# A change to a kernel

A Trainium2 kernel in raw Bass. Each change is traced through the code before it is run; then its result is given, and at the end why.

## The inputs

From the reference program:

~~~python
D_MODEL = 1024
BATCH = 1
SEQ = 256
DEPTH = 2
N_A = DEPTH // 2
N_B = DEPTH - N_A
N_DENSE = (DEPTH + 1) // 2
N_MOE = DEPTH // 2
GLA_HEADS = 4
GLA_DK = D_MODEL // 2 // GLA_HEADS
GLA_DV = D_MODEL // GLA_HEADS
GLA_QK = GLA_HEADS * GLA_DK
GLA_V = GLA_HEADS * GLA_DV
GLA_GATE_RANK = 16
GLA_GATE_NORM = 16.0
GLA_CHUNK = 64
GLA_IN = 2 * GLA_QK + GLA_V + GLA_GATE_RANK + GLA_V
SB_HEADS = 8
SB_HEAD_DIM = D_MODEL // SB_HEADS
SB_BLOCK = 128
FFN_DIM = 2816
N_EXPERTS = 8
TOP_K = 2
EXPERT_DIM = 3584
RMS_EPS = 1e-6
DEPTH_2 = 1
HEAD_DIM = 64
A_HEADS = D_MODEL // 128
B_HEADS = D_MODEL // 256
C_HEADS = D_MODEL // 256
A_DIM = A_HEADS * HEAD_DIM
B_DIM = B_HEADS * HEAD_DIM
C_DIM = C_HEADS * HEAD_DIM
D_MIX = A_DIM + B_DIM + C_DIM
IN_SPLITS = (A_DIM, A_DIM, A_DIM, A_HEADS, 2 * B_DIM, B_DIM, B_HEADS, B_HEADS, B_DIM, C_DIM, C_DIM, C_DIM, C_DIM)
IN_WIDTH = 3 * A_DIM + A_HEADS + 4 * B_DIM + 2 * B_HEADS + 4 * C_DIM
Q_BLOCK = 128
MLSTM_CHUNK = 64
EPS = 1e-6
def setup_inputs(seed=0):
    out = dict(first_inputs(seed))
    for name, value in second_inputs(seed + 1).items():
        if name != "x":
            out[name + "_2"] = value
    return out
def setup_inputs(seed=0):
    import zlib
    import numpy as np
    out = dict(_drawn_inputs(seed))
    spreads = {}
    factors = {'norm_mix_g_2': 2.69,
     'a_q_g_2': 4.95,
     'a_k_g_2': 6.463,
     'out_g_2': 3.938,
     'norm_ffn_g_2': 4.613,
     'ffn_conv_b_2': 4.601}
    for name, (base, spread) in spreads.items():
        noise = np.random.default_rng([zlib.crc32(name.encode()), seed]).standard_normal(out[name].shape)
        drawn = base * np.exp(spread * noise) if base else spread * noise
        out[name] = __import__('jax').numpy.asarray(drawn.astype(out[name].dtype))
    for name, factor in factors.items():
        out[name] = (out[name] * factor).astype(out[name].dtype)
    return out
~~~

## The kernel

This version passes the check below. Parts that the changes do not touch are left out, as marked.

~~~python
def build(nc, IN, out):
    import concourse.bass as bass
    from concourse import mybir
    from contextlib import ExitStack
    F32, F32R, I32 = mybir.dt.float32, mybir.dt.float32r, mybir.dt.int32
    ACT, ALU, AX = mybir.ActivationFunctionType, mybir.AluOpType, mybir.AxisListType
    P = 128
    _, S, D = IN["x"].shape
    TT = S // P
    KD = D // P
    EPS = 1e-6
    NEG = -1e30
    F1 = IN["ffn_w_gate"].shape[2]
    F2 = IN["w_down_2"].shape[1]
    _, NE, _, FE = IN["moe_w_gate"].shape
# ... lines 16 to 25 left out
    EJ = 512
# ... lines 27 to 41 left out
    with ctx:
# ... lines 43 to 45 left out
        def sg(name):
            if name not in sems:
                sems[name] = ctx.enter_context(nc.semaphore(name))
            return sems[name]
# ... lines 50 to 55 left out
        xT = sb("xT", [P, KD, S])
        xTh = sb("xTh", [P, KD, S], F32R)
        xTl = sb("xTl", [P, KD, S], F32R)
        acth = sb("acth", [P, 2, 512], F32R)
        actl = sb("actl", [P, 2, 512], F32R)
        yh, yl = (a.rearrange("p a n -> p (a n)").rearrange("p (k s) -> p k s", s=S) for a in (acth, actl))
        xn = sb("xn", [P, TT, D])
# ... lines 63 to 74 left out
        c_eps, c_one, c_half = cst[:, 0:1], cst[:, 1:2], cst[:, 2:34]
# ... lines 76 to 80 left out
        ssq = sb("ssq", [P, 32])
        ms = sb("ms", [P, 32])
        rstd = sb("rstd", [P, 32])
# ... lines 84 to 105 left out
        for nm, n in names:
# ... lines 107 to 112 left out
        for nm, c0, n in (("aq_b", C_AQ, 4), ("ak_b", C_AK, 4), ("bqk_b", C_BQK, 4), ("cqf_b", C_CQ, 4)):
# ... lines 114 to 130 left out
        def turn(label, b=None):
# ... lines 132 to 136 left out
        def order(halves):
            return [(t, half) for half in range(2) for t in range(TT)] if halves else \
                   [(t, half) for t in range(TT) for half in range(2)]
# ... lines 140 to 157 left out
        for lab in ("glr", ("q", 0), ("gate", 0), ("gate", 1), ("q", 1), ("k", 0), ("k", 1)):
# ... lines 159 to 167 left out
        for lab, b in ((("v", 0, 0), 4), (("v", 0, 1), 5), (("S", 0), 6), (("S", 1), 7), ("S2", 0), (("v", 1, 0), 1),
                       (("o", 0, 0), 2), (("o", 1, 0), 3), (("v", 1, 1), 4), (("vec", 0), 5), (("vec", 1), 6), (("vec", 2), 7),
                       (("r", 0, 0), 0), (("o", 0, 1), 1), (("o", 1, 1), 5), (("r", 0, 1), 6), (("y", 0, 0), 7),
                       (("r", 1, 0), 0), (("y", 1, 0), 4), (("r", 1, 1), 6), (("wo", 0, 0), 2), (("wo", 0, 1), 3),
                       (("y", 0, 1), 7), (("wo", 1, 0), 0), (("y", 1, 1), 4), (("wo", 1, 1), 6)):
# ... lines 173 to 188 left out
        for lab, b in ((("stay", 0), 0), (("z", 6), 6), (("z", 7), 7)):
# ... lines 190 to 287 left out
        for nm, c0 in (("v", 2 * GQK), ("r", 2 * GQK + GV + GR)):
# ... lines 289 to 298 left out
        w2 = IN["w_in_2"][0]
# ... lines 300 to 314 left out
        for i, (parts, last, ph) in enumerate(pieces):
# ... lines 316 to 324 left out
        def released(eng, i):
            last = pieces[i][1]
            if last[0] == "down":
                eng.wait_ge(sg("down_done_" + last[1]), last[2])
# ... lines 329 to 347 left out
        class Lo(Split):
            def one(self, i):
# ... lines 350 to 352 left out
                V.tensor_tensor(wl[:, i % NW, :], raw[:, i % NR, :], wh[:, i % NW, :].bitcast(F32),
                                ALU.subtract).then_inc(lo_of[i][0], 1)
# ... lines 355 to 373 left out
        def pairs(eng, body, split=None):
# ... lines 375 to 383 left out
        for nm in ("Q", "K", "qd", "ki", "B", "E", "m64"):
# ... lines 385 to 405 left out
        skT = xT
        sqT = ar(SH * S).rearrange("p (h s) -> p h s", h=SH)
        xq = arena[:, ar_at[0]:ar_at[0] + KD * S].rearrange("p (k s) -> p k s", k=KD)
        sE, sT, sU = (ar(SH * 384).rearrange("p (h s) -> p h s", h=SH) for _ in range(3))
        sv = xn
# ... lines 411 to 428 left out
        xgh, xgl = xTh[:, :, 0:P], xTl[:, :, 0:P]
        eactTh, eactTl = xTh[:, :, P:S], xTl[:, :, P:S]
        esg = ar(2 * EJ).rearrange("p (a n) -> p a n", a=2)
        eact = ar(2 * EJ).rearrange("p (a n) -> p a n", a=2)
        junk = arena[:, ar_at[0] - D:ar_at[0]]
        assert 2 * EJ == D
        eyh, eyl = (a.rearrange("p a n -> p (a n)") for a in (acth, actl))
        fgain = ar(D)
# ... lines 437 to 441 left out
        for nm in ("Q", "K", "A", "E", "W", "qt", "kt"):
# ... lines 443 to 465 left out
        xn1 = xn.rearrange("p t d -> p (t d)")
        b_av, b_bv, b_ci, b_bo, b_cg = (xn1[:, a:a + n] for a, n in ((0, AD), (AD, BD), (AD + BD, BD),
                                                                     (D + AD, BD), (D + AD + BD, BD)))
        ci = xn1[:, D:D + TT * BD].rearrange("p (t n) -> p t n", t=TT)
        cS, ncS, iF, nM, mS, row1 = (xT[:, i, :] for i in range(6))
        o_all = xn
# ... lines 472 to 478 stand in the diff
        ov = out[0].rearrange("(t p) d -> p t d", p=P)
        @block.sync
        def _(sp):
            for t in range(TT):
                sp.dma_start(h[:, t, :], xv[:, t, :]).then_inc(sg(f"x_in{t}"), 16)
            def load(i):
                parts, _, ph = pieces[i]
                n0 = 0
                for part in parts:
                    k, n = part.shape[1], part.shape[2]
                    sp.dma_start(of(raw, i, k)[:, :, n0:n0 + n], part).then_inc(raw_in[ph][i % NR], 16)
                    n0 += n
            def load_expert(c, e):
# ... lines 492 to 494 left out
                if kind == "d":
                    r0 = j * EJ + k * (EJ // 2)
                    src = IN["moe_w_down"][0].rearrange("e f n -> (e f) n")[bass.ds(ee * FE + r0, EJ // 2), :]
                    src = kpn(src)
                else:
                    src = IN["moe_w_gate" if kind == "g" else "moe_w_up"][0, bass.ds(ee, 1), k * (D // 2):(k + 1) * (D // 2),
                                                                          j * EJ:(j + 1) * EJ]
                    src = src.rearrange("a (k p) n -> p (a k) n", p=P)
                sp.dma_start(to.rearrange("p (k n) -> p k n", k=src.shape[1]), src).then_inc(arrived, 16)
# ... lines 504 to 514 left out
            for i, nm in enumerate(("a_q_g_2", "a_k_g_2")):
# ... lines 516 to 518 left out
            for i, (c0, n) in enumerate(((C_AF, AH), (C_BI, BH), (C_BF, BH))):
# ... lines 520 to 524 left out
            for i in range(NR, N_PRE):
                split_done(sp, i - NR)
                load(i)
                if i == pos["f1", 2, "g"]:
                    sp.dma_start(wrt[:, :, :], kpn(IN["moe_w_router"][0])).then_inc(sg("rt_in"), 16)
                    sp.wait_ge(sg("ws_zero"), 1)
                    for j, (c0, n) in enumerate(((C_AF, AH), (C_BI, BH), (C_BF, BH))):
                        for half in range(2):
                            d0 = 64 * half + WS0[j]
                            sp.dma_start(ws[:, :, d0:d0 + n], kpn(w2[:, c0:c0 + n]),
# ... lines 535 to 538 left out
            for hp in range(SH // 2):
                see(sp, ("so", hp))
# ... lines 541 to 562 left out
            for t in range(TT):
                for half in range(2):
                    gone(sp, ("f2", "acc", t, half))
# ... lines 566 to 568 left out
        def _(pool):
# ... lines 570 to 575 left out
            G(V.memset(cst[:, 0:1], EPS))
            G(V.memset(cst[:, 1:2], 1.0))
            G(V.memset(c_half, -0.5), "const")
            turn_of = [0]
            def rsqrt(c0, n):
# ... lines 581 to 600 stand in the diff
            G(V.affine_select(out=tri, in_=tri, compare_op=ALU.is_ge, fill=0.0, base=0, pattern=[[1, P]],
                              channel_multiplier=-1))
            G(V.memset(g["att"], 0.0), "masks")
            G(V.memset(lmask[:, :, :], 0.0))
            for i, mh in enumerate(LEVELS[1:-1]):
# ... lines 606 to 616 left out
            def grow(pre, T):
                for i, mh in enumerate(LEVELS[1:]):
# ... lines 619 to 647 left out
                              pattern=[[1, NE], [-1, NE]], channel_multiplier=0), "masks2")
            G(V.memset(ws[:, :, :], 0.0), "ws_zero")
# ... lines 650 to 667 stand in the diff
            pool.wait_ge(sg("hl_A"), 1)
# ... lines 669 to 675 left out
                    G(V.tensor_tensor(bc[:, b, k:S], bc[:, b, k:S], m["mt"][:, k:S], ALU.add), "b_pre")
# ... lines 677 to 684 stand in the diff
            V = nc.scalar
            hi = Hi(act, lambda i: True)
            def split_x(blocks, src=xT, written=None, to=xTh):
                for i, (lab, ix) in enumerate(blocks):
                    if written is None:
                        gone(act, lab)
                    else:
                        act.wait_ge(sg(written), i + 1)
                    A(V.activation(to[ix], src[ix], ACT.Copy), "xh_ready")
            def norm(before, after=None):
                for t in range(TT):
                    if after is not None:
                        act.wait_ge(sg(after), t + 1)
                    for lab in before(t):
                        gone(act, lab)
                    A(V.activation(xn[:, t, :], h[:, t, :], ACT.Square, accum_out=ssq[:, t:t + 1]), "ssq_ready")
            def exps(pre, T, between):
                for i, mh in enumerate(LEVELS[1:] + [P]):
# ... lines 703 to 715 left out
            norm(arrived)
            hi.upto(0)
            split_x(quarters("n0"))
            hi.upto(3)
            def query(b):
                A(V.activation(g["Q"][:, b * 512:(b + 1) * 512], see(act, ("q", b))[:, :], ACT.Copy, scale=GDK ** -0.5),
# ... lines 722 to 728 left out
            A(V.activation(g["ki"], g["ki"], ACT.Exp, scale=-1.0))
# ... lines 730 to 732 left out
            A(V.activation(g["qd"], g["B"], ACT.Exp, scale=1.0 / GATE_NORM), "gl_exp")
            A(V.activation(g["ki"], g["B"], ACT.Exp, scale=-1.0 / GATE_NORM), "gl_exp")
            key(0)
            act.wait_ge(sg("gl_ends"), 3)
            A(V.activation(ends, ends, ACT.Exp, scale=1.0 / GATE_NORM), "gl_exp")
# ... lines 738 to 746 left out
            def squares(t, hp):
                o = see(act, ("o", t, hp))
                for i in range(2):
                    k = hp * GH + 2 * t + i
                    A(V.activation(xn[:, t, (2 * hp + i) * GDV:(2 * hp + i + 1) * GDV], o[:, i * GDV:(i + 1) * GDV],
# ... lines 752 to 769 left out
            def ffn(f, conv):
                for j in range(NJ1):
                    hi.upto(pos[f, j, "g"] + NW - 1)
                    gp = see(act, (f, j, "g"))
                    if conv:
                        def last_tap(i, ps):
                            for b in range(2):
                                k = i * (F2 // P) + 2 * j + b
                                A(V.activation(f_cu[:, j % 2, (2 * i + b) * S:(2 * i + b + 1) * S], ps[:, b * S:(b + 1) * S],
                                               ACT.Identity, scale=col("tap2", k), bias=col("conv_b", k)), "conv0")
                        if j >= 2:
                            act.wait_ge(sg("act_" + f), j - 1)
                        last_tap(0, gp)
                        hi.upto(min(pos[f, j, "g"] + NW, len(pieces) - 1))
                        gone(act, (f, j, "g"))
                        A(V.activation(f_sg[:, j % 2, :], f_cu[:, j % 2, 0:512], ACT.Silu), "silu_" + f)
                        last_tap(1, see(act, (f, j, "u")))
                    else:
                        if j >= 2:
                            act.wait_ge(sg("act_" + f), j - 1)
                        A(V.activation(f_sg[:, j % 2, :], gp[:, :], ACT.Silu), frees=(f, j, "g"))
                    hi.upto(min(pos[f, j, "g"] + NW, len(pieces) - 1))
                    act.wait_ge(sg("act_" + f), j + 1)
                    A(V.activation(acth[:, j % 2, :], f_act[:, j % 2, :], ACT.Copy), "acth_" + f)
                hi.upto(min(pos[f, NJ1 - 1, "d"] + NW - 1, len(pieces) - 1))
# ... lines 795 to 838 left out
            def moe_hi(at, c):
                s = (M0 + c) % NW
                src, arrived = moe_raw(c)
# ... lines 842 to 844 left out
                V.activation(wh[:, s, :], src, ACT.Copy).then_inc(sg("hi_moe"), 1)
# ... lines 846 to 856 left out
            act.dma_start(fgain, IN["final_norm"].rearrange("(a d) -> a d", a=1).to_broadcast([P, D])).then_inc(sg("fg_in"), 16)
# ... lines 858 to 863 left out
            def experts(at, more_follow):
                for i in range(2):
# ... lines 866 to 870 left out
                    for q, (kind, j, k) in enumerate(uorder):
# ... lines 872 to 882 left out
                        if kind == "d" and j == NEJ - 1:
# ... lines 884 to 888 left out
                            V.activation(eyh[:, k * 512:(k + 1) * 512], bank[5 + k][:, :], ACT.Copy,
                                         scale=ghot).then_inc(sg("moe_yh"), 1)
# ... lines 891 to 923 left out
            def ahead(i):
# ... lines 925 to 927 left out
                if i == 4:
                    act.wait_ge(sg("row_abs"), 1)
                    A(V.activation(cS[0:72, :], cS[0:72, :], ACT.Exp, scale=-1.0))
                    A(V.activation(mS[0:72, :], mS[0:72, :], ACT.Exp, scale=-1.0))
            exps("hl", m, ahead)
# ... lines 933 to 938 left out
            for i in range(4):
                A(V.activation(rs[:, i * 512:(i + 1) * 512], see(act, ("qkss", i))[:, :], ACT.Ln, scale=1.0 / HD, bias=c_eps),
                  frees=("qkss", i))
            for i in range(2):
                A(V.activation(rs[:, i * 4 * S:(i + 1) * 4 * S], rs[:, i * 4 * S:(i + 1) * 4 * S], ACT.Exp, scale=-0.5), "qk_rstd")
# ... lines 944 to 954 left out
            for hd in range(AH):
                if hd + 1 < AH:
                    probs(hd + 1)
                if hd == 2:
                    hi.upto(pos[("w2", 1), 1])
# ... lines 960 to 964 left out
            A(V.activation(osq[:, TT * AD:TT * (AD + BD)].rearrange("p (t n) -> p t n", t=TT), o_all[:, :, AD + BD:D], ACT.Square),
              "o_sq")
            mt = see(act, "mT")[:, :].rearrange("p (a t r) -> p a t r", a=2, t=TT)
            A(V.activation(em.rearrange("p (t h) -> p t h", t=TT), mt[:, 0, :, 0:BH], ACT.Exp, scale=-1.0))
# ... lines 969 to 974 left out
            split_x(quarters("yy", True)[0:2])
            act.wait_ge(sg("o_lstm"), 1)
            A(V.activation(osq[:, TT * (AD + BD):TT * D].rearrange("p (t n) -> p t n", t=TT), o_all[:, :, AD:AD + BD], ACT.Square),
              "o_sq")
            split_x(quarters("yy", True)[2:4])
            hi.upto(pos[("w2", 1), 1] + 2)
            norm(lambda t: [("w2", 0, t), ("w2", 1, t)])
            split_x(quarters("n5"))
            hi.upto(pos[("w2", 1), 1] + NW)
            ffn("f2", True)
        @block.vector
        def _(dve):
            C = Order(dve, "dve_order")
# ... lines 988 to 1034 stand in the diff
            def evac(n, dsts, gain=None, parts=order(False), written=None):
                for t, half in parts:
                        ps = see(dve, (n, t, half))[:, :].rearrange("p (k s) -> p k s", k=4)
                        for i, (dst, nm, r0) in enumerate(dsts):
                            gains = cols(nm, r0 + 4 * half, 4) if gain is None else gain(half)
                            ins = V.tensor_tensor(dst[:, 4 * half:4 * half + 4, t * P:(t + 1) * P], ps,
                                                  gains.unsqueeze(2).to_broadcast([P, 4, P]), ALU.mult)
                            if written is not None:
                                C(ins, written)
                            elif i == len(dsts) - 1:
                                C(ins, frees=(n, t, half))
                            else:
                                C(ins)
# ... lines 1048 to 1053 left out
            def levels(pre, T, cross, between):
# ... lines 1055 to 1062 left out
                for i, mh in enumerate(LEVELS):
# ... lines 1064 to 1067 left out
                    if mh == P // 2:
# ... lines 1069 to 1071 left out
                        continue
# ... lines 1073 to 1084 left out
                return a.unsqueeze(len(shape) - 1).to_broadcast(shape)
            dve.wait_ge(sg("const"), 2)
# ... lines 1087 to 1093 stand in the diff
            for b in range(2):
# ... lines 1095 to 1100 left out
            C(V.scalar_tensor_tensor(g["qd"], g["qd"], 0.0, g["ki"], ALU.min, ALU.subtract))
# ... lines 1102 to 1104 left out
            C(V.tensor_tensor(E4, B4[:, :, :, GC - 1:GC].to_broadcast([P, GH, S // GC, GC]), B4, ALU.subtract), "gl_ends")
# ... lines 1106 to 1134 left out
            def head_means(hp):
                cs = slice(hp * GH, (hp + 1) * GH)
                dve.wait_ge(sg("gssq_ready"), GH * (hp + 1))
                C(V.tensor_scalar(ms[:, cs], ssq[:, cs], 1.0 / GDV, EPS, ALU.mult, ALU.add), "ms_ready")
# ... lines 1139 to 1144 left out
            def gated(t, hp):
                gone(dve, ("r", hp, t))
                o = see(dve, ("o", t, hp))
                for i in range(2):
                    cs = slice((2 * hp + i) * GDV, (2 * hp + i + 1) * GDV)
                    k = hp * GH + 2 * t + i
                    ins = V.scalar_tensor_tensor(xn[:, t, cs], o[:, i * GDV:(i + 1) * GDV], rstd[:, k:k + 1],
# ... lines 1152 to 1156 left out
            def two_gains(half):
                return cols("gla_head_norm", 0, 4)
            root()
            gated(0, 0)
            lo.upto(pos[("wo", 0), 0])
            evac("y", [(xT, "gla_head_norm", 0)], two_gains, order(True)[0:1])
# ... lines 1163 to 1176 stand in the diff
                    lo.upto(pos[f, j, "g"] + NW - 1)
                    if conv:
                        for i in range(2):
                            ps = see(dve, (f, j, "gu"[i]))
                            dve.wait_ge(sg("conv0"), 4 * j + 2 * (i + 1))
                            for b in range(2):
                                k = i * (F2 // P) + 2 * j + b
                                cu = f_cu[:, j % 2, (2 * i + b) * S:(2 * i + b + 1) * S]
                                x = ps[:, b * S:(b + 1) * S]
                                C(V.scalar_tensor_tensor(cu[:, 1:S], x[:, 0:S - 1], col("tap01", NF2 + k), cu[:, 1:S],
                                                         ALU.mult, ALU.add))
                                ins = V.scalar_tensor_tensor(cu[:, 2:S], x[:, 0:S - 2], col("tap01", k), cu[:, 2:S],
                                                             ALU.mult, ALU.add)
                                if b == 1:
                                    C(ins, frees=(f, j, "gu"[i]))
                                else:
                                    C(ins)
                            if i == 0:
                                lo.upto(min(pos[f, j, "g"] + NW, len(pieces) - 1))
                        dve.wait_ge(sg("silu_" + f), j + 1)
                        lhs, rhs = f_sg[:, j % 2, :], f_cu[:, j % 2, 512:1024]
                    else:
                        gone(dve, (f, j, "g"))
                        lhs, rhs = f_sg[:, j % 2, :], see(dve, (f, j, "u"))[:, :]
                    if j >= 2:
                        dve.wait_ge(sg("down_done_" + f), j - 1)
                    ins = V.tensor_tensor(f_act[:, j % 2, :], lhs, rhs, ALU.mult)
                    C(ins, "act_" + f)
                    if not conv:
                        tick(frees=(f, j, "u"))
                    lo.upto(min(pos[f, j, "g"] + NW, len(pieces) - 1))
                    dve.wait_ge(sg("acth_" + f), j + 1)
                    C(V.tensor_tensor(actl[:, j % 2, :], f_act[:, j % 2, :], acth[:, j % 2, :].bitcast(F32), ALU.subtract),
                      "actl_" + f)
                lo.upto(min(pos[f, NJ1 - 1, "d"] + 2, len(pieces) - 1))
                def last(t):
                    for half in range(2):
                        hs = h[:, t, half * 512:(half + 1) * 512]
                        C(V.tensor_tensor(hs, hs, see(dve, (f, "acc", t, half))[:, :], ALU.add), frees=(f, "acc", t, half))
                return last
            last = ffn("f1", False)
# ... lines 1218 to 1224 stand in the diff
                return a.rearrange("p (a s) -> p a s", a=3)[:, 0::2, :]
# ... lines 1226 to 1228 left out
            for hd in range(SH):
                dve.wait_ge(sg("sb_ln"), hd // 2 + 1)
                z = see(dve, ("z", hd))[:, 0:384]
                C(V.scalar_tensor_tensor(sU[:, hd, :], z, 0.0, sE[:, hd, :], ALU.min, ALU.subtract))
# ... lines 1233 to 1238 left out
            for hp in range(SH // 2):
# ... lines 1240 to 1246 stand in the diff
                dve.wait_ge(sg("hi_moe"), at(PC, c + 1))
                V.tensor_tensor(wl[:, s, :], moe_raw(c)[0], wh[:, s, :].bitcast(F32), ALU.subtract).then_inc(lo_moe, 1)
            def at_first(a, b):
                return b
            last = add_h("swo", lambda: [moe_lo_one(at_first, c) for c in range(2)])
            norm("n3", [(xT, "ffn_norm", KD)], last, True)
# ... lines 1253 to 1264 left out
            C(V.tensor_tensor(ex, lg, bcast(mx, [P, TT, NE]), ALU.subtract), "rt_max")
# ... lines 1266 to 1281 left out
            def xg_lo(half, value):
                hs = slice(4 * half, 4 * half + 4)
                dve.wait_ge(sg("moe_xh"), value)
                V.tensor_tensor(xgl[:, hs, :], xg[:, hs, :], xgh[:, hs, :].bitcast(F32), ALU.subtract).then_inc(sg("moe_xl"), 1)
            onehot(0, 1)
            C(V.tensor_reduce(cmax[0:1, 0:1], see(dve, "cnt")[0:1, 0:NE], AX.X, ALU.max), frees="cnt")
            C(V.tensor_scalar(cmax[0:1, 1:2], cmax[0:1, 0:1], P + 0.5, float(NPAIR), ALU.is_gt, ALU.mult))
# ... lines 1289 to 1306 left out
            def experts(at, more_follow):
                for i in range(2):
                    def actT_lo(j):
# ... lines 1310 to 1312 left out
                        V.tensor_tensor(eactTl[:, ks, :], bank[4][:, :].rearrange("p (k s) -> p k s", k=4),
                                        eactTh[:, ks, :].bitcast(F32), ALU.subtract).then_inc(sg("moe_actTl"), 1)
# ... lines 1315 to 1339 left out
                    for half in range(2):
                        hs = slice(half * 512, (half + 1) * 512)
                        dve.wait_ge(sg("moe_yh"), at(4, 2 * i + half + 1))
                        V.scalar_tensor_tensor(eyl[:, hs], bank[5 + half][:, :], ghot, eyh[:, hs].bitcast(F32),
                                               ALU.mult, ALU.subtract).then_inc(sg("moe_yl"), 1)
# ... lines 1345 to 1358 left out
            def both_means(t):
                a, b = slice(2 * t, 2 * t + 1), slice(2 * t + 1, 2 * t + 2)
                dve.wait_ge(sg("ssq_ready"), ssqs[0] + 2 * (t + 1))
                C(V.tensor_scalar(ms[:, a], ssq[:, a], 1.0 / D, EPS, ALU.mult, ALU.add))
                C(V.tensor_scalar(ms[:, b], ssq[:, b], 1.0 / D, None, ALU.mult))
                C(V.scalar_tensor_tensor(ms[:, b], ms[:, a], EPS, ms[:, b], ALU.mult, ALU.add), "ms_ready")
            def scale_both(t):
                root()
                C(V.tensor_scalar(xn[:, t, :], xn[:, t, :], rstd[:, 2 * t + 1:2 * t + 2], None, ALU.mult), "xn_ready")
# ... lines 1368 to 1371 left out
            tile_first("n4", [(xT, "norm_mix_g_2", 0)], lambda: scale_both(1))
# ... lines 1373 to 1394 left out
            C(V.scalar_tensor_tensor(m["A"], m["E"], 0.0, m["qt"], ALU.min, ALU.subtract))
# ... lines 1396 to 1405 left out
            C(V.tensor_tensor(m["A"], m["A"], m["W"], ALU.add), "hl_A")
# ... lines 1407 to 1442 left out
            C(V.scalar_tensor_tensor(cS[rw, :], ncS[rw, :], 0.0, cS[rw, :], ALU.min, ALU.subtract))
            C(V.scalar_tensor_tensor(mS[rw, :], nM[rw, :], 0.0, mS[rw, :], ALU.min, ALU.subtract))
# ... lines 1445 to 1448 left out
            C(V.tensor_tensor(iF[rw, :], iF[rw, :], nM[rw, :], ALU.subtract))
# ... lines 1450 to 1477 left out
            def mean_squares(c0, a, n):
                C(V.tensor_reduce(ssq[:, c0:c0 + TT * n], a.rearrange("p (g n) -> p g n", n=HD), AX.X, ALU.add))
            def scaled(a, c0, n):
                o4 = a.rearrange("p t (g n) -> p t g n", n=HD)
                C(V.tensor_tensor(o4, o4, rstd[:, c0:c0 + TT * n].rearrange("p (t g) -> p t g", t=TT).unsqueeze(3)
                                  .to_broadcast([P, TT, n, HD]), ALU.mult))
            o_b, o_c = o_all[:, :, AD:AD + BD], o_all[:, :, AD + BD:D]
# ... lines 1485 to 1488 left out
            C(V.tensor_scalar(ms[:, 0:24], ssq[:, 0:24], 1.0 / HD, EPS, ALU.mult, ALU.add), "ms_ready")
# ... lines 1490 to 1500 left out
                C(V.scalar_tensor_tensor(sS[:, hd % 3, :], p1, HD ** -0.5, Dm[:, hd % 2, :], ALU.mult, ALU.mult), frees=("P1", hd))
# ... lines 1502 to 1508 stand in the diff
                dn = den[:, t * BH:(t + 1) * BH]
# ... lines 1510 to 1517 left out
            mean_squares(24, osq[:, TT * (AD + BD):TT * D], BH)
            C(V.tensor_scalar(ms[:, 24:32], ssq[:, 24:32], 1.0 / HD, EPS, ALU.mult, ALU.add), "ms_ready")
            root()
# ... lines 1521 to 1529 stand in the diff
                last(t)
        @block.tensor
        def _(pe):
            T = nc.tensor
            def take(label):
                b, n = turns[label]
# ... lines 1536 to 1538 left out
            def done(ins, label):
                ins.then_inc(full[turns[label][0]], 1)
            n_xn = [0]
            def transposes(n, ready, parts=order(False)):
                for t, half in parts:
                    ready(t, half)
                    ps = take((n, t, half))
                    for k in range(4):
                        kk = 4 * half + k
                        ins = T.transpose(ps[:, k * P:(k + 1) * P], xn[:, t, kk * P:(kk + 1) * P], ident[:, :])
                    done(ins, (n, t, half))
            def x_done(n, tiles=range(TT)):
# ... lines 1551 to 1567 stand in the diff
                transposes(n, lambda t, half: pe.wait_ge(sg("xn_ready"), n0 + t + 1))
            def mm3(o, xh, xl, yh, yl, first, last):
# ... lines 1570 to 1576 stand in the diff
                for j in range(2):
# ... lines 1578 to 1584 stand in the diff
            def tm(nm, tiles=range(TT)):
                for t in tiles:
                    ts = slice(t * P, (t + 1) * P)
                    ps = take(nm + (t,))
                    for half in range(2):
# ... lines 1590 to 1592 left out
                        for k in range(4):
                            kk = 4 * half + k
                            ins = mm3(ps[:, :], xTh[:, kk, ts], xTl[:, kk, ts], h_[:, k, :], l_[:, k, :],
                                      kk == 0, kk == KD - 1)
                    done(ins, nm + (t,))
            def out_proj(nm, between={}):
                def part(c, t, half):
                    lab, i = (nm, c, t), pos[(nm, c), half]
                    ps = take(lab) if half == 0 else bank[turns[lab][0]]
# ... lines 1602 to 1604 left out
                    xh, xl = (yh, yl) if nm == "wo" and half == 0 else (xTh, xTl)
                    for k in range(4):
                        kk = 4 * half + k
                        ins = mm3(ps[:, :], xh[:, kk, ts], xl[:, kk, ts], h_[:, k, :], l_[:, k, :], kk == 0, kk == KD - 1)
# ... lines 1609 to 1615 stand in the diff
                        if t == TT - 1:
# ... lines 1617 to 1624 stand in the diff
                ent = [[(h_, st) for h_ in range(4)] for st in range(2)] if heads else \
                      [[(2 * b + hf, st) for st in range(2) for b in range(2)] for hf in range(2)]
# ... lines 1627 to 1631 left out
                for i, mh in enumerate(LEVELS):
                    between(i)
                    if i == 0:
                        first()
                    else:
                        pe.wait_ge(sg(pre + "_qk"), 2 * i)
                    for gg in range(2):
                        ps = take((pre, mh, gg))
                        for e, (hd, st) in enumerate(ent[gg]):
# ... lines 1641 to 1647 left out
                for gg in range(1 if heads else 2):
                    ps = take((pre, P, gg))
                    hds = range(4) if heads else [2 * b + gg for b in range(2)]
                    for e, hd in enumerate(hds):
# ... lines 1652 to 1660 left out
            done(T.transpose(take(("vec", "early"))[:, 0:V_EARLY], vrow[0:V_EARLY, 0, :], ident[0:V_EARLY, 0:V_EARLY]),
                 ("vec", "early"))
            norm("n0")
            x_done("n0")
            pe.wait_ge(sg("glr_in"), 32)
            ps = take("glr")
# ... lines 1667 to 1674 stand in the diff
                for j in range(2):
# ... lines 1676 to 1678 left out
            fm(("q", 1))
            for b in range(2):
                fm(("k", b))
# ... lines 1682 to 1727 left out
            transposes("y", y_in, order(True)[0:1])
            tm(("r", 1), [0])
            transposes("y", y_in, order(True)[1:2])
# ... lines 1731 to 1738 stand in the diff
                    split_done(pe, i)
                    h_, l_ = of(wh, i, 2), of(wl, i, 2)
                    for t in range(TT):
                        for half in range(2):
                            lab = (f, "acc", t, half)
                            ps = take(lab) if j == 0 else bank[turns[lab][0]]
                            hs = slice(half * 512, (half + 1) * 512)
                            for b in range(2):
                                ts = slice(b * S + t * P, b * S + (t + 1) * P)
                                ins = mm3(ps[:, :], acth[:, j % 2, ts], actl[:, j % 2, ts], h_[:, b, hs], l_[:, b, hs],
                                          j == 0 and b == 0, j == NJ1 - 1 and b == 1)
                            if j == NJ1 - 1:
                                done(ins, lab)
# ... lines 1752 to 1772 stand in the diff
                ps = take(("z", hd))
                T.matmul(ps[:, 0:S], skT[:, hd, 0:P], sqT[:, hd, :], start=True, stop=True)
                done(T.matmul(ps[:, S:384], skT[:, hd, P:S], sqT[:, hd, P:S], start=True, stop=True), ("z", hd))
            def sums(hd):
# ... lines 1777 to 1780 left out
                T.matmul(ps[:, P:S], nafter[:, :], sT[:, hd, P:S], start=False, stop=False)
# ... lines 1782 to 1788 stand in the diff
            pe.wait_ge(sg("masks2"), 1)
# ... lines 1790 to 1798 left out
            for hp in range(SH // 2):
                ps = take(("so", hp))
# ... lines 1801 to 1807 left out
                done(ins, ("so", hp))
            out_proj("swo")
            norm("n3")
            pe.wait_ge(sg("rt_in"), 16)
            ps = take("lg")
            for t in range(TT):
                x_done("n3", [t])
                for k in range(KD):
                    ins = T.matmul(ps[:, t * NE:(t + 1) * NE], xT[:, k, t * P:(t + 1) * P], wrt[:, k, :],
# ... lines 1817 to 1828 left out
            def gather(half, b):
                for k in range(4):
                    kk = 4 * half + k
                    for t in range(TT):
                        ins = T.matmul(b[:, k * P:(k + 1) * P], xn[:, t, kk * P:(kk + 1) * P], oh[:, t, :],
# ... lines 1834 to 1931 left out
                experts(lambda a, b: again * a + ((NPAIR - 2) * a + b), True)
# ... lines 1933 to 1941 stand in the diff
            def rows():
                pe.wait_ge(sg("ws_in"), 96)
                for i, nm in enumerate(("cf", "bi", "bf")):
                    ps = take(nm)
                    for k in range(KD):
                        ins = T.matmul(ps[0:72, 0:S], ws[:, k, WS0[i]:WS0[i] + 72], xT[:, k, :], start=(k == 0), stop=(k == KD - 1))
                    done(ins, nm)
            def project(i):
                for nm in hl_pieces.get(i, []):
# ... lines 1951 to 1954 left out
                    else:
                        fm(nm)
# ... lines 1957 to 2012 left out
            for a, row in enumerate((mS, iF)):
# ... lines 2014 to 2043 left out
            for hd in range(BH):
# ... lines 2045 to 2047 left out
                if hd == BH - 2:
# ... lines 2049 to 2056 stand in the diff
    from concourse import mybir
    from concourse.bass_utils import run_bass_kernel_spmd
    nc = bacc.Bacc("TRN2", target_bir_lowering=False, num_devices=1)
    arrays, aps = {}, {}
    for name, a in inputs.items():
# ... lines 2062 to 2069 left out
~~~

## The check

Each version is built for the chip and then run in the instruction-level simulator with its race detector on. The run must end, and the outputs must be finite and agree with the reference within bounds. A version can fail by a data race, a semaphore race, a deadlock, NaN or inf, wrong values, a read of memory that it has not written, or a refusal by the build. The simulator fills memory that was never written with NaN and refuses most reads of bytes that still belong to an earlier tile. The race detector takes semaphore waits and drains, with what follows from them, as order. Queue order serves between TensorE's matmuls and transposes, except in the row-tile case below; on another engine it does not order a compute instruction's write after an earlier compute instruction's read, whatever the distance. It also counts as data races, when nothing orders them, two engines on one PSUM bank and 32-partition quadrant, reads included; two matmuls from different row tiles of one tiling mode into one bank and quadrant; and two Pool instructions in which different Q7 cores both read or both write the same 16 partitions, the cores being counted from each operand's start partition. A wait on an engine's compute instruction covers its earlier compute instructions. Most reads of SBUF or PSUM bytes last written under another tensor's name are refused, padding included.

## Change 1, to the kernel above

~~~diff
--- before.py
+++ after.py
@@ -472,7 +472,14 @@
         def quarters(n, halves=False):
             return [((n, t, half), (slice(None), slice(4 * half, 4 * half + 4), slice(t * P, (t + 1) * P)))
                     for t, half in order(halves)]
-        X_HALF = 2
+        XL = {"n0": "PPDD", "y": "DDDD", "n1": "DDDD", "n2": "DDDD", "q2": "PPDD", "so": "DDPP", "n4": "DDDD", "yy": "DDDD",
+              "n5": "DDDD"}
+        xl_at, n_xl = {}, {"P": 0, "D": 0}
+        for nm, who in XL.items():
+            for i, w in enumerate(who):
+                n_xl[w] += 1
+                xl_at[nm, i] = (sg("xl_pool" if w == "P" else "xl_ready"), n_xl[w])
+        xh_at = {(nm, i): 4 * x + i + 1 for x, nm in enumerate(XL) for i in range(4)}
         head_pairs = [(("so", hp), (slice(None), slice(2 * hp, 2 * hp + 2), slice(None))) for hp in range(SH // 2)]
         block = ctx.enter_context(nc.Block())
         xv = IN["x"][0].rearrange("(t p) d -> p t d", p=P)
@@ -581,20 +588,19 @@
                 turn_of[0] += 1
                 pool.wait_ge(sg("ms_ready"), turn_of[0])
                 G(V.tensor_tensor(rstd[:, c0:c0 + n], ms[:, c0:c0 + n], c_half[:, 0:n], ALU.pow), "rstd_ready")
-            def norm(blocks=None, last=False):
+            n_sq = [0]
+            def norm():
                 for t in range(TT):
-                    rsqrt(t, 1)
-                if blocks is not None:
-                    split_x(blocks, last=last)
-            n_x = [0]
-            def split_x(blocks, src=xT, last=False):
+                    n_sq[0] += 1
+                    pool.wait_ge(sg("ssq_ready"), n_sq[0])
+                    G(V.scalar_tensor_tensor(rstd[:, t:t + 1], ssq[:, t:t + 1], D * EPS, c_half[:, 0:1], ALU.add, ALU.pow), "rstd_ready")
+            def split_x(nm, blocks, src=xT):
                 for i, (lab, ix) in enumerate(blocks):
-                    n_x[0] += 1
-                    if (i >= X_HALF) == last:
-                        pool.wait_ge(sg("xh_ready"), n_x[0])
+                    if XL[nm][i] == "P":
+                        pool.wait_ge(sg("xh_ready"), xh_at[nm, i])
                         G(V.tensor_tensor(xTl[ix], src[ix], xTh[ix].bitcast(F32), ALU.subtract), "xl_pool")
             norm()
-            split_x(quarters("n0"))
+            split_x("n0", quarters("n0"))
             G(V.memset(g["m64"], 1.0))
             G(V.memset(g["m64"].rearrange("p (c s) -> p c s", s=GC)[:, :, 0:1], 0.0), "scan_mask")
             G(V.memset(tri, 1.0))
@@ -650,18 +656,16 @@
             for hp in range(2):
                 rsqrt(hp * GH, GH)
             lo.upto(pos[("wo", 1), 1])
-            split_x(quarters("y", True), last=True)
-            norm(quarters("n1"))
+            norm()
             pool.wait_ge(sg("act_f1"), NJ1)
             G(V.memset(nones, -1.0), "nones")
-            norm(quarters("n2"), True)
-            split_x(quarters("n2"), xq)
-            split_x(head_pairs, last=True)
+            norm()
+            split_x("q2", quarters("n2"), xq)
+            split_x("so", head_pairs)
             norm()
             pool.wait_ge(sg("more_ready"), 1)
             for t in range(TT):
                 rsqrt(2 * t, 2)
-            split_x(quarters("n4"), last=True)
             pool.wait_ge(sg("xn_ready"), 5 * TT)
             G(V.memset(m["kt"], 0.0))
             G(V.memset(bv[:, :, :, 64:65], 1.0), "mix_zero")
@@ -677,8 +681,8 @@
             lo.upto(pos[("w2", 1), 1])
             rsqrt(0, 24)
             rsqrt(24, 8)
-            split_x(quarters("yy", True), last=True)
-            norm(quarters("n5"))
+            n_sq[0] += 2 * TT
+            norm()
         @block.scalar
         def _(act):
             A = Order(act, "act_order")
@@ -988,47 +992,47 @@
             V = nc.vector
             ssqs = [0]
             lo = Lo(dve, lambda i: i not in by_pool)
-            def split_x(blocks, src=xT, first=False, hi_lo=(xTh, xTl)):
-                for i, (lab, ix) in enumerate(blocks):
-                    n_x[0] += 1
-                    if (i < X_HALF) != first:
-                        continue
-                    dve.wait_ge(sg("xh_ready"), n_x[0])
-                    C(V.tensor_tensor(hi_lo[1][ix], src[ix], hi_lo[0][ix].bitcast(F32), ALU.subtract), "xl_ready")
-            n_x = [0]
-            def mean_square(t, k):
-                dve.wait_ge(sg("ssq_ready"), k)
-                C(V.tensor_scalar(ms[:, t:t + 1], ssq[:, t:t + 1], 1.0 / D, EPS, ALU.mult, ALU.add), "ms_ready")
+            def split_x(nm, blocks, some=range(4), src=xT, hi_lo=(xTh, xTl)):
+                for i in some:
+                    if XL[nm][i] == "D":
+                        ix = blocks[i][1]
+                        dve.wait_ge(sg("xh_ready"), xh_at[nm, i])
+                        C(V.tensor_tensor(hi_lo[1][ix], src[ix], hi_lo[0][ix].bitcast(F32), ALU.subtract), "xl_ready")
             def root():
                 rst[0] += 1
                 dve.wait_ge(sg("rstd_ready"), rst[0])
             def norm(n, dsts, add=lambda t: None, ahead=False, written=None, early=True):
-                k = ssqs[0] = ssqs[0] + TT
+                ssqs[0] += TT
                 def scale(t):
                     root()
-                    C(V.tensor_scalar(xn[:, t, :], h[:, t, :], rstd[:, t:t + 1], None, ALU.mult), "xn_ready")
+                    C(V.tensor_scalar(xn[:, t, :], h[:, t, :], rstd[:, t:t + 1], float(D) ** 0.5, ALU.mult, ALU.mult), "xn_ready")
                 add(0)
-                mean_square(0, k - 1)
                 if early:
                     scale(0)
                     add(1)
                 else:
                     add(1)
                     scale(0)
-                if early and not ahead:
-                    evac(n, dsts, None, order(False)[0:2])
-                mean_square(1, k)
                 if ahead:
                     tile_first(n, dsts, lambda: scale(1), written, n != "n3")
-                else:
-                    scale(1)
-                    evac(n, dsts, None, order(False)[2 if early else 0:4])
+                    return
+                if early:
+                    evac(n, dsts, None, order(False)[0:2])
+                if early and n != "n0":
+                    split_x(n, quarters(n), [0])
+                scale(1)
+                if early and n != "n0":
+                    split_x(n, quarters(n), [1])
+                evac(n, dsts, None, order(False)[2 if early else 0:4])
+                split_x(n, quarters(n), [2, 3])
             def tile_first(n, dsts, between, written=None, split=True):
                 evac(n, dsts, None, order(False)[0:2], written)
                 between()
                 if split:
-                    split_x(quarters(n), first=True)
+                    split_x(n, quarters(n), [0, 1])
                 evac(n, dsts, None, order(False)[2:4], written)
+                if split:
+                    split_x(n, quarters(n), [2, 3])
             rst = [0]
             def tick(name=None, frees=None):
                 C(V.tensor_copy(scr[:, :], c_one), name, frees)
@@ -1087,7 +1091,6 @@
             def first_vectors():
                 C(V.tensor_copy(vT[:, 0, 0:V_EARLY], see(dve, ("vec", "early"))[:, 0:V_EARLY]), frees=("vec", "early"))
             norm("n0", [(xT, "attn_norm", 0)], lambda t: first_vectors() if t == 0 else None, early=False)
-            split_x(quarters("n0"))
             lo.upto(0)
             C(V.tensor_copy(glrT, see(dve, "glr")[0:GR, 0:S]), frees="glr")
             lo.upto(1)
@@ -1163,14 +1166,16 @@
             gated(1, 0)
             lo.upto(pos[("wo", 1), 0])
             evac("y", [(xT, "gla_head_norm", 0)], two_gains, order(True)[1:2])
-            split_x(quarters("y", True), first=True, hi_lo=(yh, yl))
+            split_x("y", quarters("y", True), [0, 1], hi_lo=(yh, yl))
             root()
             gated(0, 1)
             gated(1, 1)
-            evac("y", [(xT, "gla_head_norm", 0)], two_gains, order(True)[2:4])
+            evac("y", [(xT, "gla_head_norm", 0)], two_gains, order(True)[2:3])
+            split_x("y", quarters("y", True), [2])
+            evac("y", [(xT, "gla_head_norm", 0)], two_gains, order(True)[3:4])
+            split_x("y", quarters("y", True), [3])
             last = add_h("wo", lambda: lo.upto(pos[("wo", 1), 1] + 2))
             norm("n1", [(xT, "ffn_norm", 0)], last)
-            split_x(quarters("n1"))
             lo.upto(pos[("wo", 1), 1] + NW)
             def ffn(f, conv):
                 for j in range(NJ1):
@@ -1218,7 +1223,7 @@
             norm("n2", [(xT, "kv_norm", 0)], last, True, "kv_x", False)
             evac("n2", [(xq, "attn_norm", KD)])
             lo.upto(pos["sq", 1])
-            split_x(quarters("n2"), xq)
+            split_x("q2", quarters("n2"), src=xq)
             lo.upto(pos["sq", 2] + NW)
             dve.wait_ge(sg("masks2"), 1)
             def two(a):
@@ -1240,7 +1245,7 @@
                 C(V.tensor_copy(xT[:, 2 * hp:2 * hp + 2, :].rearrange("p k s -> p (k s)"), see(dve, ("so", hp))[:, :]),
                   frees=("so", hp))
                 if hp == 1:
-                    split_x(head_pairs, first=True)
+                    split_x("so", head_pairs)
             lo.upto(pos["sq", 3] + NW)
             def moe_lo_one(at, c):
                 s = (M0 + c) % NW
@@ -1502,7 +1507,7 @@
             evac("yy", [(xT, "out_g_2", 0)], None, order(True)[0:2])
             scaled(o_c, 16, CH)
             C(V.tensor_tensor(o_c, o_c, cg, ALU.mult))
-            split_x(quarters("yy", True), first=True)
+            split_x("yy", quarters("yy", True), [0, 1])
             gone(dve, "mT")
             for t in range(TT):
                 ps = see(dve, ("bo", t))[:, 0:BH * 65].rearrange("p (h n) -> p h n", h=BH)
@@ -1521,9 +1526,9 @@
             scaled(o_b, 24, BH)
             C(V.tensor_tensor(o_b, o_b, bog, ALU.mult), "o_done")
             evac("yy", [(xT, "out_g_2", 0)], None, order(True)[2:4])
+            split_x("yy", quarters("yy", True), [2, 3])
             last = add_h("w2", lambda: lo.upto(pos[("w2", 1), 1] + 2))
             norm("n5", [(xT, "norm_ffn_g_2", 0)], last)
-            split_x(quarters("n5"))
             lo.upto(pos[("w2", 1), 1] + NW)
             last = ffn("f2", True)
             for t in range(TT):
@@ -1551,17 +1556,9 @@
                 for t in tiles:
                     for half in range(2):
                         gone(pe, (n, t, half))
-            def x_split():
-                n_x[0] += 1
-                pe.wait_ge(sg("xl_pool"), X_HALF * n_x[0] - 1)
-                pe.wait_ge(sg("xl_ready"), X_HALF * n_x[0] - 1)
-            def x_first():
-                n_x[0] += 1
-                pe.wait_ge(sg("xl_ready"), X_HALF * n_x[0])
-            def x_rest():
-                pe.wait_ge(sg("xl_pool"), X_HALF * n_x[0])
-                pe.wait_ge(sg("xl_ready"), X_HALF * n_x[0])
-            n_x = [0]
+            def x_low(nm, some):
+                for i in some:
+                    pe.wait_ge(*xl_at[nm, i])
             def norm(n):
                 n0 = n_xn[0]
                 n_xn[0] += TT
@@ -1570,7 +1567,7 @@
                 T.matmul(o, xh, yh, start=first, stop=False)
                 T.matmul(o, xh, yl, start=False, stop=False)
                 return T.matmul(o, xl, yh, start=False, stop=last)
-            def fm(label, fresh=False):
+            def fm(label, fresh=None):
                 ps, i = take(label), pos[label]
                 split_done(pe, i)
                 h_, l_ = of(wh, i, KD), of(wl, i, KD)
@@ -1578,7 +1575,7 @@
                     js = slice(j * P, (j + 1) * P)
                     for k in range(KD):
                         if fresh and j == 0 and k == KD // 2:
-                            x_rest()
+                            x_low(fresh, (1, 3))
                         ins = mm3(ps[:, j * S:(j + 1) * S], h_[:, k, js], l_[:, k, js], xTh[:, k, :], xTl[:, k, :],
                                   k == 0, k == KD - 1)
                 done(ins, label)
@@ -1609,7 +1606,8 @@
                     if half:
                         done(ins, lab)
                     return ins
-                x_first()
+                x = {"wo": "y", "swo": "so", "w2": "yy"}[nm]
+                x_low(x, (0, 1))
                 for c in range(2):
                     for t in range(TT):
                         ins = part(c, t, 0)
@@ -1617,8 +1615,8 @@
                             ins.then_inc(sg("down_done_" + nm), 1)
                         if TT * c + t in between:
                             between[TT * c + t]()
-                x_rest()
                 for t in range(TT):
+                    x_low(x, (2 + t,) if nm != "swo" else (2, 3))
                     for c in range(2):
                         part(c, t, 1)
             def levels(pre, T_, heads, between, first):
@@ -1667,8 +1665,8 @@
             for k in range(KD):
                 ins = T.matmul(ps[0:GR, 0:S], wglr[:, k, :], xT[:, k, :], start=(k == 0), stop=(k == KD - 1))
             done(ins, "glr")
-            x_split()
-            fm(("q", 0), True)
+            x_low("n0", (0, 2))
+            fm(("q", 0), "n0")
             gone(pe, "glr")
             for b in range(2):
                 ps = take(("gate", b))
@@ -1731,8 +1729,8 @@
             tm(("r", 1), [1])
             out_proj("wo", {1: lambda: transposes("y", y_in, order(True)[2:3]), 2: lambda: transposes("y", y_in, order(True)[3:4])})
             norm("n1")
-            x_split()
-            def ffn(f):
+            x_low("n1", (0, 2))
+            def ffn(f, x):
                 def down(j):
                     pe.wait_ge(sg("actl_" + f), j + 1)
                     i = pos[f, j, "d"]
@@ -1752,21 +1750,21 @@
                     if j < NJ1 - 1:
                         ins.then_inc(sg("down_done_" + f), 1)
                 for j in range(NJ1):
-                    fm((f, j, "g"), j == 0)
+                    fm((f, j, "g"), None if j else x)
                     fm((f, j, "u"))
                     if j:
                         down(j - 1)
                 down(NJ1 - 1)
-            ffn("f1")
+            ffn("f1", "n1")
             norm("n2")
-            x_first()
+            x_low("n2", (0, 1))
             tm(("sv", 0), [0])
-            x_rest()
+            x_low("n2", (2, 3))
             tm(("sv", 0), [1])
             for b in range(4):
                 fm(("sk", b))
             tm(("sv", 1))
-            x_split()
+            x_low("q2", (0, 2))
             def scores(hd):
                 gone(pe, ("sk", hd // 2))
                 gone(pe, ("sq", hd // 2))
@@ -1782,7 +1780,7 @@
                 T.matmul(ps[:, P:S], nones, sT[:, hd, S:384], start=False, stop=False)
                 done(T.matmul(ps[:, S:384], nafter[:, :], sT[:, hd, S:384], start=False, stop=True), ("stay", hd))
             for b in range(4):
-                fm(("sq", b), b == 0)
+                fm(("sq", b), None if b else "q2")
                 if b:
                     for hd in (2 * b - 2, 2 * b - 1):
                         scores(hd)
@@ -1933,9 +1931,9 @@
             experts(lambda a, b: more * a + ((NPAIR - 1) * a + b), False)
             pe.wait_ge(sg("moe_h"), more * 8 + (8 * NPAIR + 1))
             norm("n4")
-            x_first()
+            x_low("n4", (0, 1))
             tm(("cig",), [0])
-            x_rest()
+            x_low("n4", (2, 3))
             tm(("cig",), [1])
             for b in range(2):
                 fm(("cqf", b))
@@ -2049,8 +2047,8 @@
                     transposes("yy", lambda t, half: pe.wait_ge(sg("o_a"), 1), order(True)[0:2])
             out_proj("w2", {2: lambda: transposes("yy", lambda t, half: pe.wait_ge(sg("o_done"), 1), order(True)[2:4])})
             norm("n5")
-            x_split()
-            ffn("f2")
+            x_low("n5", (0, 2))
+            ffn("f2", "n5")
 def kernel(**inputs):
     import numpy as np
     import concourse.bacc as bacc
~~~

### Trace

1. The hunks in order.
   - `X_HALF` becomes a table `XL`, with `xl_at` and `xh_at` giving absolute wait values.
   - Pool `norm` reads `ssq` on `ssq_ready` and writes `rstd`. `split_x` follows the table.
   - The Pool calls for y, n1, n2, n4, yy and n5 go. `n_sq[0] += 2 * TT` is added.
   - Vector drops `mean_square`, scales by `float(D) ** 0.5` and takes more low parts into `xTl`.
   - `tile_first` splits four blocks, and the y and yy splits move.
   - TensorE gets `x_low`, a `fresh` that names a norm, and finer waits in `out_proj`.

2. Are the `xl_ready` and `xl_pool` numbers in emission order? The table gives D: n0 1-2, y 3-6, n1 7-10, n2 11-14, q2 15-16, so 17-18, n4 19-22, yy 23-26, n5 27-30. P: n0 1-2, q2 3-4, so 5-6.
   - Vector emits n0 [2,3] at the end of `norm`.
   - It emits y as [0,1], [2], [3], and n1 as [0], [1], [2,3].
   - It emits n2 in `tile_first` before q2, then so, n4, yy and n5.
   - n3 has `split` False, so `XL["n3"]` is never looked up.
   - Pool emits n0, q2, so. The orders agree.

3. Is `xh_at` in step with ScalarE's `xh_ready`? Each name gets four values: n0 1-4, y 5-8, q2 17-20, n5 33-36. The old counters gave the same numbers, with one count per block over the same nine names; the `n_x` in each old split counted all four blocks. ScalarE's side does not change.

4. Do the blocks cover what TensorE reads?
   - `order(False)` gives 0=(t0,h0), 1=(t0,h1), 2=(t1,h0), 3=(t1,h1). `fm` with k<4 reads half 0 of both tiles, so `(0, 2)`; at k=4 it waits for `(1, 3)`.
   - `tm` on tile 0 takes `(0, 1)`.
   - In y and yy, `order(True)` gives 2=(t0,h1), 3=(t1,h1), and `(2 + t,)` matches tile t.
   - For swo the blocks are head pairs over all of S; k 0-3 are pairs 0 and 1, and the rest waits for `(2, 3)`.
   - The high part follows, because each low part waits for its own `xh_at`.
   - For n0, `xl_pool` 1 and `xl_ready` 1 bring xh 1 and 3.

5. Is the arithmetic of the new norm right? The old factor was (ssq/D + EPS)^-0.5. The new one is (ssq + D*EPS)^-0.5 times sqrt(D), which is the same value. With D=1024 the factor is 32 and the constant is 0.001024. The scaling takes a `[P, 1]` fp32 pointer and an immediate, and `mult` and `mult` act in turn.

6. Is `scalar_tensor_tensor` legal on Pool with `add` and `pow`? All operands are SBUF fp32 `[P, 1]`, so the PSUM prohibition is not touched. `pow` against `c_half` already runs there in `tensor_tensor`. The Trainium skill does not say that this opcode is barred on Pool. This stays a small risk of a refused build.

7. Do the counters of the mean squares close?
   - Pool waits for `ssq_ready` 1,2 (n0), 3,4 (n1), 5,6 (n2) and 7,8 (n3).
   - `both_means` waits for `ssqs[0] + 2 * (t + 1)` = 10 and 12, so the final double norm adds four.
   - `n_sq` goes from 8 to 12 and n5 waits for 13 and 14.
   - `ms_ready` is now raised by `head_means` (2), `both_means` (2) and the two mixer ones. `turn_of` moves only in `rsqrt`, also 2+2+2.
   - `rstd_ready` remains one per `root()`.

8. Removing `mean_square` takes away an order: Pool used to be held behind Vector by `ms_ready`. Can Pool write `rstd[:, 0]` while Vector still reads the old value?
   - For n1 the readers are the `gated` calls. ScalarE's Square of `h` waits through `gone` for the wo release that Vector's add raises after all of `gated`. Pool follows ScalarE.
   - For n2 the f1 adds come after both `scale` calls of n1.
   - For n5 the w2 adds come after the `scaled` calls.
   - In a norm with `early` False, Vector can read column 0 while Pool writes column 1, which are different bytes.

9. The reader of `ssq` is now Pool. Can ScalarE overwrite `ssq[:, 0]` first? Before n2's Square, ScalarE waits for f1 adds, which follow Vector's `root()` on Pool's n1 increments. For `squares`, the path goes through TensorE's `("o", ...)`, which follows `x_low` of n0 and so `root()`. `mean_squares` on Vector follows n3's roots. Closed.

10. Vector lost its own wait on `ssq_ready` before writing `xn`, where Square left its output. `root()` waits for Pool, which waited for that Square; that chain orders it.

11. Can Vector's low parts write `xTl` while TensorE reads it? For y block 2, `see` of `("y", 0, 1)` stands after both `tm(("r", 1), ...)` in TensorE order, and the skill's PSUM page has matmuls completing in program order. For n1 and n5 the transposes follow `out_proj`. For n4 blocks 2 and 3 they follow the experts, which used `eactTl`. For yy 2 and 3 the transposes come after the earlier projections' reads of `xTl`.

12. Can the new mid-norm waits deadlock?
    - In n1, Vector waits for xh 9 after `evac` of tile 0. ScalarE's norm needs only add(0) and add(1), both before that, and block 0 needs only `gone` of (n1,0,0). xh 10 likewise needs nothing from tile 1.
    - In n2, `written="kv_x"` gives counts 1-4 from `evac`, two before [0,1] and two before [2,3]. The `xq` evacuation that frees the banks comes later, and ScalarE waits for `kv_x` instead.
    - In y, block 2's transpose is `between[1]`. It needs gated data issued earlier, and xh 7 needs only its release. ScalarE's y and n1 lines are left out, so their exact interleaving is not shown.
    - In yy, ScalarE waits for `o_lstm` before blocks 2 and 3. Vector's `mean_squares(24, ...)` already waits behind the Square there, so no cycle forms.

13. Does Pool's remaining reading of `xT` stay ordered against Vector's next `evac`? n0's parts are waited for by TensorE as `xl_pool` 1 and 2, before the y transposes that Vector sees. The so parts are 5 and 6, awaited before half 1 of swo, and n3's transposes come after. q2's 3 and 4 are awaited in the first `sq`.

14. Weighed: every count, the arithmetic and the order chains close on the printed lines. The riskiest new access is Pool's `rstd` write off `ssq_ready`, closed by ScalarE's `gone` on Vector's adds. Left over are the opcode on Pool and the ScalarE lines not shown. The forecast is that the version passes.

Verdict before the run: it passes the check (chance of passing: 82 in 100).

### Result

The version was refused by the build.

~~~text
ValueError: I-1342: Engine Pool is invalid for TensorScalarPtr instruction. Must be DVE. A scalar_tensor_tensor runs only on the Vector engine (DVE), and the compiler refuses the program. Use nc.vector.scalar_tensor_tensor
  line 2065, in kernel: build(nc, aps, out)
  line 575, in build: @block.gpsimd
  line 602, in _: norm()
  line 596, in norm: G(V.scalar_tensor_tensor(rstd[:, t:t + 1], ssq[:, t:t + 1], D * EPS, c_half[:, 0:1], ALU.add, ALU.pow), "rstd_ready")
~~~

## Trying a fix

Step 6 found this risk and left it open as "a small risk of a refused build". I-1342 is that refusal: Pool's `norm` issues `scalar_tensor_tensor`, which must run on DVE. A repair must supply the add and the `pow` through opcodes that Pool already issues.

~~~diff
--- before.py
+++ after.py
@@ -594,5 +594,8 @@
                     n_sq[0] += 1
                     pool.wait_ge(sg("ssq_ready"), n_sq[0])
-                    G(V.scalar_tensor_tensor(rstd[:, t:t + 1], ssq[:, t:t + 1], D * EPS, c_half[:, 0:1], ALU.add, ALU.pow), "rstd_ready")
+                    r = rstd[:, t:t + 1]
+                    G(V.memset(r, D * EPS))
+                    G(V.tensor_tensor(r, ssq[:, t:t + 1], r, ALU.add))
+                    G(V.tensor_tensor(r, r, c_half[:, 0:1], ALU.pow), "rstd_ready")
             def split_x(nm, blocks, src=xT):
                 for i, (lab, ix) in enumerate(blocks):
~~~

Pool already issues `memset` and `tensor_tensor` with `add` and with `pow`, so the opcode is legal. All three writes to `rstd` follow the `ssq_ready` wait, and only the last raises `rstd_ready`, so step 8's order and the counts stand. No memory is added. The three in-place steps rely on `G` to order them, as the writes to `tri` do. A second fault behind the refused build, perhaps in left-out ScalarE lines, is the main risk; passing is likely. Chance of passing: 83 in 100.

The patched version passed the check.

The run confirms that the message is cured and that the unchanged waits and counts pass; the patched version was not run on a chip. The three `G` operations keep the new norm on Pool and give up only the fused form, three instructions standing for one. No other printed Pool line issues `scalar_tensor_tensor`. The run does not show that all three must be separate instructions. Nor was a repair bound to opcodes that Pool already issues, as the try says: before the change, Vector's `mean_square` did the multiply and add with `tensor_scalar`. The definition of `G` stands in left-out lines, so the printed code does not show how it orders the three in-place steps; the race detector raised nothing against them.

## Why change 1 failed

The deciding rule comes from the message: the opcode on that engine is enough for the refusal, so shapes, dtypes and semaphore values play no part.

In the kernel before the change, Vector's `mean_square` did the multiply and add with `tensor_scalar`, and Pool's `rsqrt` did only a `V.tensor_tensor` with `ALU.pow`. That split needed no `scalar_tensor_tensor` on Pool. The change fused an add and the power into one Pool instruction.

On a chip. The build refuses this version, so no program exists and nothing reaches a chip.

The trace in hindsight. Step 6 raised the right question and then rated it too low. It answered with PSUM access and with `pow` in `tensor_tensor`, so legality of the operands and of the ALU operation was taken for legality of the instruction form. Finding no bar is not evidence that the form is accepted.

The printed code offered a warning, though no proof. Every `scalar_tensor_tensor` printed in the earlier kernel stands in `@block.vector`, while the printed Pool arithmetic uses `tensor_tensor`. Among the printed lines, the changed one alone put that form on Pool, and step 14 should have weighed it above the `rstd` write that it called the riskiest new access.

The counts in steps 2, 3 and 7 hold on recounting: `xl_ready` ends at 30, `xl_pool` at 6, and n5 waits for `ssq_ready` 13 and 14. Step 5's arithmetic is right as well. The patched version keeps the new wait scheme and the factor `float(D) ** 0.5` unchanged.

To carry over. When a change moves work to another engine or fuses it there, check that the engine takes the instruction form itself as well as its ALU operations and operands: `scalar_tensor_tensor` runs only on Vector, whereas on Pool a `memset` followed by `tensor_tensor` with `add` and `tensor_tensor` with `pow` was accepted.
